# A change to a kernel

A Trainium2 kernel in Tile for eight cores. Each change is traced through the code before it is run; then its result is given, and at the end why.

## The reference

~~~python
import jax, jax.numpy as jnp
from jax import lax
import numpy as np
D_MODEL = 1024
BATCH = 1
SEQ = 512
DEPTH = 1
MEM_LEN = 256
CONV_WIDTH = 512
CONV_K = 3
HG_HEADS = 4
HG_F = 128
HG_I = 128
HG_QK = HG_HEADS * HG_F
HG_WIDTH = HG_HEADS * HG_I
HG_CHUNK = 32
MEM_HEADS = 4
MEM_HEAD_DIM = 128
MEM_WIDTH = MEM_HEADS * MEM_HEAD_DIM
N_BRANCH = 3
BRANCH_WIDTH = 512
D_FF = 4 * D_MODEL
ALPHA = (2.0 * DEPTH) ** 0.25
BETA = (8.0 * DEPTH) ** -0.25
LN_EPS = 1e-5
RMS_EPS = 1e-6
IN_SPLITS = (CONV_WIDTH, CONV_WIDTH, CONV_WIDTH, HG_QK, HG_QK, HG_WIDTH, HG_WIDTH, MEM_WIDTH, D_MODEL, D_MODEL, D_MODEL)
IN_COLS = sum(IN_SPLITS)
kernel_name = "hybrid_conv_hgrn2_memattn_postnorm"
def _layer_norm(x, g, b):
    xf = x.astype(jnp.float32)
    mu = jnp.mean(xf, axis=-1, keepdims=True)
    var = jnp.mean(jnp.square(xf - mu), axis=-1, keepdims=True)
    y = (xf - mu) * lax.rsqrt(var + LN_EPS) * g.astype(jnp.float32) + b.astype(jnp.float32)
    return y.astype(x.dtype)
def _short_conv_mixer(gate_b, gate_c, h, conv_w):
    u = gate_c * h
    seq = u.shape[1]
    u_pad = jnp.pad(u, ((0, 0), (CONV_K - 1, 0), (0, 0)))
    y = u_pad[:, 0:seq] * conv_w[0]
    for tap in range(1, CONV_K):
        y = y + u_pad[:, tap:tap + seq] * conv_w[tap]
    return gate_b * y
def _hgrn2_mixer(q, f_logit, i, g, lb, norm_w):
    bsz, seq, _ = q.shape
    n_chunk = seq // HG_CHUNK
    f32 = jnp.float32
    fl = f_logit.astype(f32)
    lb = lb.astype(f32)
    sig = jax.nn.sigmoid(fl)
    log_f = jnp.log(lb + (1.0 - lb) * sig)
    k = (1.0 - lb) * jax.nn.sigmoid(-fl)
    def to_chunks(t, d):
        return t.reshape(bsz, n_chunk, HG_CHUNK, HG_HEADS, d).transpose(0, 3, 1, 2, 4)
    qc = to_chunks(jax.nn.silu(q.astype(f32)), HG_F)
    kc = to_chunks(k, HG_F)
    vc = to_chunks(i.astype(f32), HG_I)
    bc = jnp.cumsum(to_chunks(log_f, HG_F), axis=3)
    b_ref = bc[:, :, :, HG_CHUNK // 2 - 1:HG_CHUNK // 2, :]
    b_last = bc[:, :, :, -1:, :]
    causal = jnp.tril(jnp.ones((HG_CHUNK, HG_CHUNK), dtype=bool))
    scores = jnp.einsum('bhntf,bhnsf->bhnts', qc * jnp.exp(bc - b_ref), kc * jnp.exp(b_ref - bc))
    scores = jnp.where(causal, scores, 0.0)
    o_intra = jnp.einsum('bhnts,bhnsv->bhntv', scores, vc)
    q_in = qc * jnp.exp(bc)
    k_out = kc * jnp.exp(b_last - bc)
    decay = jnp.exp(b_last[:, :, :, 0, :])
    def step(state, xs):
        q_n, k_n, v_n, dec_n = xs
        o_n = jnp.einsum('bhtf,bhfv->bhtv', q_n, state)
        state = dec_n[..., None] * state + jnp.einsum('bhsf,bhsv->bhfv', k_n, v_n)
        return state, o_n
    xs = (jnp.moveaxis(q_in, 2, 0), jnp.moveaxis(k_out, 2, 0), jnp.moveaxis(vc, 2, 0), jnp.moveaxis(decay, 2, 0))
    init = jnp.zeros((bsz, HG_HEADS, HG_F, HG_I), f32)
    _, o_inter = lax.scan(step, init, xs)
    o = o_intra + jnp.moveaxis(o_inter, 0, 2)
    o = o.transpose(0, 2, 3, 1, 4).reshape(bsz, seq, HG_HEADS, HG_I)
    o = o * lax.rsqrt(jnp.mean(o * o, axis=-1, keepdims=True) + RMS_EPS) * norm_w.astype(f32)
    o = o.reshape(bsz, seq, HG_WIDTH) * jax.nn.silu(g.astype(f32))
    return o.astype(q.dtype)
def _memory_attention(q, mem_k, mem_v):
    bsz, seq, _ = q.shape
    qh = q.reshape(bsz, seq, MEM_HEADS, MEM_HEAD_DIM)
    kh = mem_k.reshape(bsz, MEM_LEN, MEM_HEADS, MEM_HEAD_DIM)
    vh = mem_v.reshape(bsz, MEM_LEN, MEM_HEADS, MEM_HEAD_DIM)
    s = jnp.einsum('bthd,bmhd->bhtm', qh, kh).astype(jnp.float32) * (MEM_HEAD_DIM ** -0.5)
    p = jax.nn.softmax(s, axis=-1).astype(vh.dtype)
    o = jnp.einsum('bhtm,bmhd->bthd', p, vh)
    return o.reshape(bsz, seq, MEM_WIDTH)
def _hybrid_layer(x, mem, lb, w_in, conv_w, hg_norm_w, w_mem_k, w_mem_v, w_branch, b_gate, w_o,
                  ln1_g, ln1_b, w_up, w_down, ln2_g, ln2_b):
    bsz, seq, _ = x.shape
    proj = jnp.einsum('bsd,dc->bsc', x, w_in)
    split_idx = [int(v) for v in np.cumsum(IN_SPLITS)[:-1]]
    cb, cc, ch, hq, hf, hi, hg, mq, ga, gb, gc = jnp.split(proj, split_idx, axis=-1)
    y_a = _short_conv_mixer(cb, cc, ch, conv_w)
    y_b = _hgrn2_mixer(hq, hf, hi, hg, lb, hg_norm_w)
    y_c = _memory_attention(mq, jnp.einsum('bmd,dw->bmw', mem, w_mem_k), jnp.einsum('bmd,dw->bmw', mem, w_mem_v))
    b_ga, b_gb, b_gc = jnp.split(b_gate, N_BRANCH, axis=-1)
    merged = (jax.nn.sigmoid(ga + b_ga) * jnp.einsum('bsw,wd->bsd', y_a, w_branch[0])
              + jax.nn.sigmoid(gb + b_gb) * jnp.einsum('bsw,wd->bsd', y_b, w_branch[1])
              + jax.nn.sigmoid(gc + b_gc) * jnp.einsum('bsw,wd->bsd', y_c, w_branch[2]))
    mixed = jnp.einsum('bsd,de->bse', merged, w_o)
    x = _layer_norm(ALPHA * x + mixed, ln1_g, ln1_b)
    h = jnp.square(jax.nn.relu(jnp.einsum('bsd,df->bsf', x, w_up)))
    x = _layer_norm(ALPHA * x + jnp.einsum('bsf,fd->bsd', h, w_down), ln2_g, ln2_b)
    return x
def setup_float32(seed: int = 0) -> dict:
    key = jax.random.key(0)
    ks = jax.random.split(key, 20)
    nrm = jax.random.normal
    f32 = jnp.float32
    return {
        'x': nrm(ks[0], (BATCH, SEQ, D_MODEL), f32),
        'mem': nrm(ks[1], (BATCH, MEM_LEN, D_MODEL), f32),
        'lower_bounds': 0.02 * nrm(ks[2], (DEPTH, HG_QK), f32),
        'w_in': nrm(ks[3], (DEPTH, D_MODEL, IN_COLS), f32) * D_MODEL ** -0.5,
        'conv_w': nrm(ks[4], (DEPTH, CONV_K, CONV_WIDTH), f32) * CONV_K ** -0.5,
        'hg_norm_w': 1.0 + 0.02 * nrm(ks[5], (DEPTH, HG_I), f32),
        'w_mem_k': nrm(ks[6], (DEPTH, D_MODEL, MEM_WIDTH), f32) * D_MODEL ** -0.5,
        'w_mem_v': nrm(ks[7], (DEPTH, D_MODEL, MEM_WIDTH), f32) * (D_MODEL ** -0.5 * BETA),
        'w_branch': nrm(ks[8], (DEPTH, N_BRANCH, BRANCH_WIDTH, D_MODEL), f32) * (BRANCH_WIDTH ** -0.5 * BETA),
        'b_gate': 0.02 * nrm(ks[9], (DEPTH, N_BRANCH * D_MODEL), f32),
        'w_o': nrm(ks[10], (DEPTH, D_MODEL, D_MODEL), f32) * (D_MODEL ** -0.5 * BETA),
        'ln1_g': 1.0 + 0.02 * nrm(ks[11], (DEPTH, D_MODEL), f32),
        'ln1_b': 0.02 * nrm(ks[12], (DEPTH, D_MODEL), f32),
        'w_up': nrm(ks[13], (DEPTH, D_MODEL, D_FF), f32) * (D_MODEL ** -0.5 * BETA),
        'w_down': nrm(ks[14], (DEPTH, D_FF, D_MODEL), f32) * (D_FF ** -0.5 * BETA),
        'ln2_g': 1.0 + 0.02 * nrm(ks[15], (DEPTH, D_MODEL), f32),
        'ln2_b': 0.02 * nrm(ks[16], (DEPTH, D_MODEL), f32),
    }
def reference_float32(x, mem, lower_bounds, w_in, conv_w, hg_norm_w, w_mem_k, w_mem_v, w_branch, b_gate, w_o,
              ln1_g, ln1_b, w_up, w_down, ln2_g, ln2_b):
    lb_soft = jax.nn.softmax(lower_bounds.astype(jnp.float32), axis=0)
    lb_all = jnp.cumsum(lb_soft, axis=0) - lb_soft[0:1]
    for layer in range(DEPTH):
        x = _hybrid_layer(x, mem, lb_all[layer], w_in[layer], conv_w[layer], hg_norm_w[layer],
                          w_mem_k[layer], w_mem_v[layer], w_branch[layer], b_gate[layer], w_o[layer],
                          ln1_g[layer], ln1_b[layer], w_up[layer], w_down[layer], ln2_g[layer], ln2_b[layer])
    return x
_drawn_inputs = setup_float32
def setup_float32(seed=0):
    import zlib
    import numpy as np
    out = dict(_drawn_inputs(seed))
    spreads = {}
    factors = {'mem': 6.068,
     'hg_norm_w': 64.0,
     'w_mem_k': 6.932,
     'w_mem_v': 5.81,
     'b_gate': 8.0,
     'ln1_g': 7.595,
     'ln1_b': 7.854,
     'ln2_g': 8.165,
     'ln2_b': 8.173}
    for name, (base, spread) in spreads.items():
        noise = np.random.default_rng([zlib.crc32(name.encode()), seed]).standard_normal(out[name].shape)
        drawn = base * np.exp(spread * noise) if base else spread * noise
        out[name] = __import__('jax').numpy.asarray(drawn.astype(out[name].dtype))
    for name, factor in factors.items():
        out[name] = (out[name] * factor).astype(out[name].dtype)
    return out
def setup_inputs():
    return {k: jnp.asarray(v).astype(jnp.bfloat16) for k, v in setup_float32(0).items()}
def reference(**inputs):
    out = reference_float32(**{k: v.astype(jnp.float32) for k, v in inputs.items()})
    return jax.tree.map(lambda v: v.astype(jnp.bfloat16), out)
~~~

## The kernel

This version passes the check below. Parts that the changes do not touch are left out, as marked.

~~~python
import concourse.bass as bass
import concourse.tile as tile
from concourse import mybir
from concourse.masks import make_identity
ALL = ("core_a", "core_b", "hbm")
ALPHA = 2.0 ** 0.25
LN_EPS = 1e-5
RMS_EPS = 1e-6
AF = mybir.ActivationFunctionType
OP = mybir.AluOpType
F32 = mybir.dt.float32
BF = mybir.dt.bfloat16
U16 = mybir.dt.uint16
AX = mybir.AxisListType
def input_shard_spec():
    return {
        "conv_w": (None, None, ALL),
        "w_mem_k": (None, None, ("core_a", "core_b")),
        "w_mem_v": (None, None, ("core_a", "core_b")),
        "w_branch": (None, None, None, ALL),
        "w_o": (None, None, ALL),
        "w_up": (None, None, ALL),
        "w_down": (None, ALL, None),
    }
def kernel(tc, ins, outs):
    nc = tc.nc
    PE, ACT, DVE, POOL, SP = nc.tensor, nc.scalar, nc.vector, nc.gpsimd, nc.sync
    ET = mybir.EngineType
# ... lines 29 to 31 left out
    o_cb, o_cc, o_ch, o_q, o_f, o_i, o_g, o_mq, o_ga = 0, 512, 1024, 1536, 2048, 2560, 3072, 3584, 4096
    with tc.sbuf_pool(name="sb", bufs=1) as sb, tc.sbuf_pool(name="tfp", bufs=12) as ctx_tf, \
# ... lines 34 to 36 left out
        def T(shape, dt, name):
            return sb.tile(shape, dt, name=name)
        def TF(shape, dt, name):
            return ctx_tf.tile(shape, dt, name="tf")
        def P(shape=(128, 512), dt=F32):
            return pp.tile(list(shape), dt, name="ps")
        ev_a = T([128, 8, 256], BF, "ev_a")
        ev_b = T([128, 8, 256], BF, "ev_b")
        ev_c = T([128, 8, 256], BF, "ev_c")
        ev_m = [T([128, 8, 128], BF, f"ev_m{q}") for q in range(4)]
        zall = T([128, 8, 514], BF, "zall")
        ev_z = [zall[:, :, 2 + 128 * q:130 + 128 * q] for q in range(4)]
        ev_s = [T([128, 2, 256], BF, f"ev_s{h}") for h in range(2)]
        ev_p = [T([128, 1026], BF, f"ev_p{t}") for t in range(3)] + [T([128, 2, 514], BF, "ev_p3")]
        ev_pp = [e[:] for e in ev_p[:3]] + [ev_p[3][:, i, :] for i in range(2)]
        ev_oo = [T([128, 8, 256], BF, f"ev_oo{i}") for i in range(2)]
        ev_o = [ev_oo[t // 2][64 * (t % 2):64 * (t % 2) + 64, :, :] for t in range(4)]
        recv = [ev_a[:], ev_b[:], ev_c[:]] + [e[:] for e in ev_m] + ev_z + [e[0:16, :, :] for e in ev_s] + ev_pp + ev_o
        x_sb = T([128, 4, 1024], BF, "x_sb")
        for t in range(4):
            (ACT if t % 2 else SP).dma_start(out=x_sb[:, t, :], in_=x[t * 128:(t + 1) * 128, :])
        ACT.preload_act_table_set("natural_log_exp_and_others")
        warm = T([128, 512], BF, "warm")
        DVE.memset(warm[:], 0.0)
        ident = T([128, 128], BF, "ident")
        make_identity(nc, ident[:])
        scanm = T([128, 512], BF, "scanm")
        POOL.memset(scanm[:], 1.0)
        POOL.memset(scanm[:].rearrange("p (n c) -> p n c", c=128)[:, :, 0:1], 0.0)
        KV = T([128, 2, 640], BF, "KV")
        POOL.memset(KV[:], 0.0)
        xT = T([128, 8, 512], BF, "xT")
        pidg = POOL.partition_id()
        nw_b = T([128, 1], BF, "nw_b")
        POOL.dma_start(out=nw_b[:], in_=ins["hg_norm_w"][0].rearrange("(p o) -> p o", o=1))
# ... lines 72 to 75 left out
        POOL.dma_start(out=bg_b[:], in_=ins["b_gate"][0].rearrange("(b c) -> c b", b=3)[bass.ds(pidg * 128, 128), :])
        cmask = T([128, 4, 32], BF, "cmask")
        POOL.memset(cmask[:], 1.0)
        POOL.affine_select(out=cmask[:], in_=cmask[:], pattern=[[32, 4], [1, 32]], compare_op=OP.is_ge,
                           fill=0.0, base=0, channel_multiplier=-1)
# ... lines 81 to 93 left out
        with tc.collective(replica_groups=groups, shared_outs=recv, sems=len(recv)) as cc, \
# ... lines 95 to 97 left out
            s_m, s_z, s_s, s_p, s_o = sem[3:7], sem[7:11], sem[11:13], sem[13:18], sem[18:22]
            def bcast(dst, src, sem, **kw):
                dst = dst[tuple([slice(None)] * len(dst.shape))]
                inc = cc.remote_dma_broadcast_einops(dst, src, remote_sem=sem, **kw)
                cc.wait_inc(sem, inc, acquire=[dst])
# ... lines 103 to 106 left out
            pidt = PE.partition_id()
            def wcol(name, pieces):
                n = sum(p[1] for p in pieces)
                w = T([128, 8, n], BF, name)
                c = 0
                for off, k in pieces:
                    SP.dma_start(out=w[:, :, c:c + k],
                                 in_=w_in[:, bass.ds(off, k)].rearrange("(k p) n -> p k n", p=128))
                    c += k
                return w
            wf = wcol("wf", [(hd * 128 + o_f, 128)])
            wq = wcol("wq", [(hd * 128 + o_q, 128)])
            wi = wcol("wi", [(hd * 128 + o_i, 128)])
            wgg = wcol("wgg", [(hd * 128 + o_g, 128)])
            wcv = wcol("wcv", [(pid * 64 + o_cb, 64), (pid * 64 + o_cc, 64), (pid * 64 + o_ch, 64)])
            mem_sb = T([128, 2, 1024], BF, "mem_sb")
            SP.dma_start(out=mem_sb[:], in_=mem.rearrange("(t p) d -> p t d", p=128))
            wk = T([128, 8, 128], BF, "wk")
            wv = T([128, 8, 128], BF, "wv")
            def wmem(w, nm):
                SP.dma_start(out=w[:], in_=ins[nm][0].rearrange("(p k) n -> p k n", k=8))
            wmq = wcol("wmq", [(hd * 128 + o_mq, 128)])
            wmem(wk, "w_mem_k")
            wmem(wv, "w_mem_v")
# ... lines 131 to 144 left out
            wdn = T([128, 4, 1024], BF, "wdn")
            gbo = T([128, 2, 128], BF, "gbo")
            gb2r = T([4, 2, 256], BF, "gb2r")
            def late_loads(which):
                if which == 0:
                    DVE.memset(wo[0:1, 0, 0:1], 0.0)
                    SP.dma_start(out=wo[:], in_=ins["w_o"][0].rearrange("(r p) c -> p r c", p=128))
                    SP.dma_start(out=wup[:, :, 0:256], in_=ins["w_up"][0][:, 0:256].rearrange("(r p) c -> p r c", p=128))
                elif which == 1:
                    DVE.memset(wup[0:1, 0, 256:257], 0.0)
                    SP.dma_start(out=wup[:, :, 256:512], in_=ins["w_up"][0][:, 256:512].rearrange("(r p) c -> p r c", p=128))
                elif which == 2:
                    DVE.memset(gbo[0:1, 0, 0:1], 0.0)
                    for i, nm in enumerate(("g", "b")):
                        SP.dma_start(out=gbo[:, i, :], in_=ins["ln1_" + nm][0][bass.ds(pid * 128, 128)]
                                     .rearrange("(o d) -> o d", o=1).to_broadcast([128, 128]))
                        SP.dma_start(out=gb2r[:, i, :], in_=ins["ln2_" + nm][0].rearrange("(c d) -> c d", c=4))
                else:
                    DVE.memset(wdn[0:1, 0, 0:1], 0.0)
                    SP.dma_start(out=wdn[:], in_=ins["w_down"][0].rearrange("(r p) c -> p r c", p=128))
            pw_ = P()
            for _ in range(6):
                PE.matmul(pw_[:], lhsT=warm[:, 0:128], rhs=warm[:], start=True, stop=True)
            for t in range(4):
                p = P((128, 1024), BF)
                for k in range(8):
                    PE.transpose(p[:, k * 128:(k + 1) * 128], x_sb[:, t, k * 128:(k + 1) * 128], ident[:])
                for kk in range(2):
                    o = xT[:, 4 * kk:4 * kk + 4, t * 128:(t + 1) * 128]
                    i_ = p[:, kk * 512:(kk + 1) * 512].rearrange("p (k t) -> p k t", k=4)
                    if kk:
                        ACT.copy(out=o, in_=i_)
                    else:
                        DVE.tensor_copy(out=o, in_=i_)
            own = bass.ds((pidt % 2) * 256, 256)
            ownv = bass.ds((pidv % 2) * 256, 256)
            def proj(w, m=128):
                p = P()
                for k in range(8):
                    PE.matmul(p[:m, :], lhsT=w[:, k, 0:m], rhs=xT[:, k, :], start=(k == 0), stop=(k == 7))
                return p
            def proj_own(w):
                p = P((128, 256))
                for k in range(8):
                    PE.matmul(p[:], lhsT=w[:, k, :], rhs=xT[:, k, own], start=(k == 0), stop=(k == 7))
                return p
            fc = TF([128, 512], F32, "fc")
            pf = proj(wf)
            DVE.tensor_scalar(out=fc[:], in0=pf[:], scalar1=-44.0, scalar2=None, op0=OP.max)
            ef = TF([128, 512], F32, "ef")
            ACT.activation(out=ef[:], in_=fc[:], func=AF.Exp, scale=-1.0)
            Lf = TF([128, 512], F32, "Lf")
            ACT.activation(out=Lf[:], in_=ef[:], func=AF.Ln, bias=1.0)
            cs = TF([128, 512], F32, "cs")
            DVE.tensor_tensor_scan(out=cs[:], data0=scanm[:], data1=Lf[:], initial=0.0, op0=OP.mult, op1=OP.add)
            fL = TF([128, 512], F32, "fL")
            POOL.tensor_tensor(out=fL[:], in0=fc[:], in1=Lf[:], op=OP.add)
            pq = proj_own(wq)
            eq = TF([128, 256], F32, "eq")
            ACT.activation(out=eq[:], in_=pq[:], func=AF.Exp, scale=-1.0)
            DVE.tensor_scalar(out=eq[:], in0=eq[:], scalar1=1.5e19, scalar2=None, op0=OP.min)
            csv = cs[:].rearrange("p (n c) -> p n c", c=32)
            Rr = csv[:, :, 15:16]
            d1 = TF([128, 512], F32, "d1")
            DVE.tensor_tensor(out=d1[:].rearrange("p (n c) -> p n c", c=32), in0=csv,
                              in1=Rr.to_broadcast([128, 16, 32]), op=OP.subtract)
# ... lines 211 to 262 left out
            ACT.activation(out=eg[:], in_=pgg[:], func=AF.Exp, scale=-1.0)
            def proj_cv(c):
                p = P((128, 256))
                for k in range(8):
                    for h in range(2):
                        PE.matmul(p[64 * h:64 * h + 64, :], lhsT=wcv[:, k, 64 * c:64 * c + 64],
                                  rhs=xT[:, k, 256 * h:256 * h + 256], start=(k == 0), stop=(k == 7))
                return p
            pch = proj_cv(2)
            pcc = proj_cv(1)
            pcb = proj_cv(0)
            pkT = P(dt=BF)
            for b in range(3):
                PE.transpose(pkT[:, b * 128:(b + 1) * 128], kb[:, b, :], ident[:])
            kbT = T([128, 3, 128], BF, "kbT")
            DVE.tensor_copy(out=kbT[:], in_=pkT[:, 0:384].rearrange("p (b f) -> p b f", b=3))
            DVE.tensor_scalar(out=eg[:], in0=eg[:], scalar1=1.5e19, scalar2=None, op0=OP.min)
            ch = TF([128, 256], F32, "ch")
            ACT.copy(out=ch[:], in_=pch[:])
            cb = TF([128, 256], F32, "cb")
            ACT.copy(out=cb[:], in_=pcb[:])
            pS = P((128, 256))
            for b in range(2):
# ... lines 286 to 308 left out
            def tap(k):
                DVE.scalar_tensor_tensor(out=ca[:], in0=upad[:, k:k + 256], scalar=cw[:, k:k + 1], in1=ca[:],
                                         op0=OP.mult, op1=OP.add)
# ... lines 312 to 323 left out
            for k2 in range(2):
                o = memT[:, 4 * k2:4 * k2 + 4, :]
                i_ = mp[k2][:].rearrange("p (j m) -> p j m", j=4)
                if k2:
                    ACT.copy(out=o, in_=i_)
                else:
                    DVE.tensor_copy(out=o, in_=i_)
            ACT.activation(out=eg[:], in_=eg[:], func=AF.Ln, bias=1.0)
            ACT.activation(out=eg[:], in_=eg[:], func=AF.Exp, scale=-1.0)
            pmq = proj_own(wmq)
            mq = T([128, 256], BF, "mq")
            tap(1)
            tap(2)
            ya = T([128, 256], BF, "ya")
            DVE.tensor_tensor(out=ya[:], in0=cb[:], in1=ca[:], op=OP.mult)
            bcast(ev_a, ya[:], s_a, repeat="R p f -> S p R f")
            DVE.tensor_scalar(out=mq[:], in0=pmq[:], scalar1=128.0 ** -0.5, scalar2=None, op0=OP.mult)
            gs = TF([128, 256], F32, "gs")
            DVE.scalar_tensor_tensor(out=gs[:], in0=pgg[:], scalar=nw[:, 0:1], in1=eg[:], op0=OP.mult, op1=OP.mult)
            po = P((128, 256))
            for b in range(2):
                PE.matmul(po[:, b * 128:(b + 1) * 128], lhsT=vi[:, bass.ds((pidt % 2) * 2 + b, 1), :].rearrange("p o v -> p (o v)"),
                          rhs=Am[:, b, :], start=(b == 0), stop=False, skip_group_check=True)
            for b in range(2):
                PE.matmul(po[:, b * 128:(b + 1) * 128], lhsT=Sall[:, bass.ds((pidt % 2) * 2 + b, 1), :].rearrange("p o v -> p (o v)"),
                          rhs=qb[:, b, :], start=False, stop=(b == 1), skip_group_check=True)
            pk = P((128, 256))
            for k in range(8):
                PE.matmul(pk[:], lhsT=wk[:, k, :], rhs=memT[:, k, :], start=(k == 0), stop=(k == 7))
            o2 = T([128, 256], BF, "o2")
            ACT.activation(out=o2[:], in_=po[:], func=AF.Square)
            KT = T([128, 256], BF, "KT")
            DVE.tensor_copy(out=KT[:], in_=pk[:])
            og = TF([128, 256], F32, "og")
            DVE.tensor_tensor(out=og[:], in0=po[:], in1=gs[:], op=OP.mult)
            pv_ = P((128, 256))
            def values(t):
                for k in range(8):
                    PE.matmul(pv_[:, t * 128:(t + 1) * 128], lhsT=memT[:, k, t * 128:(t + 1) * 128], rhs=wv[:, k, :],
                              start=(k == 0), stop=(k == 7))
# ... lines 364 to 376 left out
            for t in range(2):
                DVE.reduce_max(out=mx[t][:], in_=pA[t][:], axis=AX.X, negate=True)
                ACT.activation(out=pe[:, t, :], in_=pA[t][:], func=AF.Exp, bias=mx[t][:], accum_out=sm[:, t:t + 1])
            ACT.preload_act_table_set("sigmoid_and_others")
            yb = T([128, 256], BF, "yb")
            DVE.tensor_tensor(out=yb[:], in0=og[:], in1=rl[:], op=OP.mult)
            bcast(ev_b, yb[:], s_b, repeat="R p f -> S p R f")
            POOL.tensor_copy(out=wa[64:128, :, :], in_=wa[0:64, :, :])
            DVE.reciprocal(out=sm[:], in_=sm[:])
            Dn = T([128, 2, 128], BF, "Dn")
            for t in range(2):
                DVE.tensor_scalar(out=Dn[:, t, :], in0=ident[:], scalar1=sm[:, t:t + 1], scalar2=None, op0=OP.mult)
            def tok(h):
                return slice(256 * h, 256 * h + 256)
            gate = T([128, 3, 512], BF, "gate")
            def gates(b, h):
                p = P((128, 256))
                for k in range(8):
                    PE.matmul(p[:], lhsT=wg[b][:, k, :], rhs=xT[:, k, tok(h)], start=(k == 0), stop=(k == 7))
                ACT.activation(out=gate[:, b, tok(h)], in_=p[:], func=AF.Sigmoid, bias=bg[:, b:b + 1])
# ... lines 397 to 441 left out
            DVE.tensor_copy(out=zall[:, :, 0:2], in_=pgt[:].rearrange("p (i k) -> p k i", i=2))
            cgb = T([128, 4, 128], BF, "cgb")
            POOL.memset(cgb[:], 0.0)
            g1o = T([128, 1], F32, "g1o")
            DVE.tensor_copy(out=g1o[:], in_=zall[:, bass.ds(pidv, 1), 0:1].rearrange("p o i -> p (o i)"))
            pab = [None] * 4
            pcs = [None] * 4
            mab = [T([128, 128], BF, f"mab{q}") for q in range(4)]
            def branch_ab(c):
                for r in range(8):
                    for h in range(2):
                        PE.matmul(pab[c + 2 * h][:, 0, :], lhsT=wa[64 * h:64 * h + 64, r, :],
                                  rhs=ev_a[64 * h:64 * h + 64, r, 128 * c:128 * c + 128], start=(r == 0), stop=(r == 7))
                for h in range(2):
                    for hh in range(4):
                        PE.matmul(pab[c + 2 * h][:, 1, :], lhsT=wb[:, hh, :], rhs=ev_b[:, 2 * hh + h, 128 * c:128 * c + 128],
                                  start=(hh == 0), stop=(hh == 3))
            def merge_ab(q):
                m2 = TF([128, 2, 128], BF, "m2")
                DVE.tensor_tensor(out=m2[:], in0=pab[q][:], in1=gate[:, 0:2, 128 * q:128 * q + 128], op=OP.mult)
                DVE.tensor_tensor(out=mab[q][:], in0=m2[:, 0, :], in1=m2[:, 1, :], op=OP.add)
            def branch_c(q):
                h, c = q // 2, q % 2
                p = P((128, 128))
                for hh in range(4):
                    PE.matmul(p[:], lhsT=wc[:, hh, :], rhs=ev_c[:, 2 * hh + h, 128 * c:128 * c + 128],
                              start=(hh == 0), stop=(hh == 3))
                mb = T([128, 128], BF, f"mb{q}")
                DVE.tensor_tensor(out=mb[:], in0=p[:], in1=gate[:, 2, 128 * q:128 * q + 128], op=OP.mult)
                DVE.tensor_tensor(out=mb[:], in0=mb[:], in1=mab[q][:], op=OP.add)
                bcast(ev_m[q], mb[:], s_m[q], repeat="R p f -> S p R f")
# ... lines 473 to 477 left out
            def mix(q):
                tq = slice(128 * q, 128 * q + 128)
                pw = P((128, 128))
                for r in range(8):
                    PE.matmul(pw[:], lhsT=wo[:, r, :], rhs=ev_m[q][:, r, :], start=(r == 0), stop=(r == 7))
                DVE.scalar_tensor_tensor(out=z[:, tq], in0=xT[:, bass.ds(pidv, 1), tq].rearrange("p o t -> p (o t)"),
                                         scalar=ALPHA, in1=pw[:], op0=OP.mult, op1=OP.add)
                DVE.tensor_scalar(out=zg[:, tq], in0=z[:, tq], scalar1=g1o[:], scalar2=None, op0=OP.mult)
                bcast(ev_z[q], zg[:, tq], s_z[q], repeat="R p f -> S p R f")
                ACT.activation(out=z2[:, tq], in_=z[:, tq], func=AF.Square)
            def stats(h):
                pst = P((128, 256))
                PE.matmul(pst[:], lhsT=e01[:, 0, :], rhs=z[:, tok(h)], start=True, stop=False)
                PE.matmul(pst[:], lhsT=e01[:, 1, :], rhs=z2[:, tok(h)], start=False, stop=True)
                DVE.tensor_copy(out=st[h][:, 0, :], in_=pst[:2, :])
                DVE.tensor_tensor(out=st[h][:, 1, :], in0=pst[:2, :], in1=st[h][:, 0, :], op=OP.subtract)
                bcast(ev_s[h][0:16, :, :], st[h][:], s_s[h], repeat="R p h f -> S (p R) h f")
            def tokmajor(h):
                pzt = P((128, 256), BF)
                for t2 in range(2):
                    t = 2 * h + t2
                    PE.transpose(pzt[:, t2 * 128:(t2 + 1) * 128], z[:, t * 128:(t + 1) * 128], ident[:])
                ACT.copy(out=zt[:, 2 * h:2 * h + 2, :], in_=pzt[:].rearrange("p (t d) -> p t d", t=2))
            for q in range(4):
                pab[q] = P((128, 2, 128))
            branch_ab(0)
            branch_ab(1)
            merge_ab(0)
            merge_ab(1)
            branch_c(0)
            branch_c(1)
            late_loads(1)
            gates(0, 1)
            gates(1, 1)
            merge_ab(2)
            merge_ab(3)
# ... lines 514 to 519 left out
            branch_c(3)
            tokmajor(0)
            late_loads(2)
            hT = T([128, 4, 512], BF, "hT")
            r2 = T([128, 4], F32, "r2")
            ab = T([128, 2, 128], F32, "ab")
            xn = T([128, 4, 128], F32, "xn")
            xr = x_sb
            POOL.memset(xr[:], 0.0)
            pu = [[None] * 4 for _ in range(2)]
            corrL = T([128, 512], BF, "corrL")
            def up(h, m):
                pu[h][m] = P()
                for r in range(8):
                    lo = 2 if h else 0
                    PE.matmul(pu[h][m][:, lo:258], lhsT=wup[:, r, m * 128:(m + 1) * 128],
                              rhs=zall[:, r, 256 * h + lo:256 * h + 258], start=(r == 0), stop=(r == 7), skip_group_check=True)
                if h == 0:
                    ACT.copy(out=cgb[:, m, :].rearrange("p (i c) -> p i c", c=32)[:, 0:2, 0:1],
                             in_=pu[h][m][:, 0:2].unsqueeze(2))
            def corr(m):
                p = P((128, 128), BF)
                PE.transpose(p[:], cgb[:, m, :], ident[:])
                ACT.copy(out=corrL[:, m * 128:(m + 1) * 128], in_=p[:])
            xst = [None] * 2
            def up_stats(h):
                ptm = P((128, 4))
                pst = P((128, 512))
                for i in range(2):
                    for hl in range(2):
                        PE.matmul(pst[:, i * 256:(i + 1) * 256], lhsT=sel[:, i, :], rhs=ev_s[h][:, hl, :],
                                  start=(hl == 0), stop=(hl == 1))
                for t2 in range(2):
                    for hl in range(2):
                        PE.matmul(ptm[:, 2 * t2:2 * t2 + 2], lhsT=ev_s[h][:, hl, t2 * 128:(t2 + 1) * 128],
                                  rhs=sel[:, :, 0], start=(hl == 0), stop=(hl == 1))
                var = TF([64, 256], F32, "var")
                ACT.activation(out=var[:], in_=pst[0:64, 0:256], func=AF.Square)
                DVE.tensor_scalar(out=corrR[h][0:1, :], in0=pst[0:1, 0:256], scalar1=-1.0, scalar2=None, op0=OP.mult)
                DVE.tensor_tensor(out=var[:], in0=pst[0:64, 256:512], in1=var[:], op=OP.subtract)
                DVE.tensor_scalar(out=var[:], in0=var[:], scalar1=0.0, scalar2=None, op0=OP.max)
                ACT.activation(out=var[:], in_=var[:], func=AF.Ln, bias=eps_r[0:64, 1:2])
                ACT.activation(out=corrR[h][32:33, :], in_=var[32:33, :], func=AF.Exp, scale=0.5)
                tm = T([128, 2, 2], F32, f"tm{h}")
                DVE.tensor_copy(out=tm[:], in_=ptm[:].rearrange("p (t i) -> p t i", i=2))
                xst[h] = tm
            def residual(h):
                tm = xst[h]
                vt = T([128, 2, 2], F32, f"vt{h}")
                DVE.tensor_tensor(out=vt[:, :, 0:1], in0=tm[:, :, 0:1], in1=tm[:, :, 0:1], op=OP.mult)
                DVE.tensor_tensor(out=vt[:, :, 0:1], in0=tm[:, :, 1:2], in1=vt[:, :, 0:1], op=OP.subtract)
                DVE.tensor_scalar(out=vt[:, :, 0:1], in0=vt[:, :, 0:1], scalar1=0.0, scalar2=LN_EPS,
                                  op0=OP.max, op1=OP.add)
                ACT.activation(out=vt[:, :, 1:2], in_=vt[:, :, 0:1], func=AF.Ln)
                ACT.activation(out=vt[:, :, 1:2], in_=vt[:, :, 1:2], func=AF.Exp, scale=-0.5)
                DVE.reciprocal(out=r2[:, 2 * h:2 * h + 2].unsqueeze(2), in_=vt[:, :, 0:1])
                for t2 in range(2):
                    t = 2 * h + t2
                    POOL.tensor_scalar(out=xn[:, t, :], in0=zt[:, t, :], scalar1=tm[:, t2, 0:1],
                                       scalar2=vt[:, t2, 1:2], op0=OP.subtract, op1=OP.mult)
                POOL.tensor_tensor(out=xn[:, 2 * h:2 * h + 2, :], in0=xn[:, 2 * h:2 * h + 2, :],
                                   in1=ab[:, 0, :].unsqueeze(1).to_broadcast([128, 2, 128]), op=OP.mult)
                POOL.tensor_tensor(out=xr[:, 2 * h:2 * h + 2, bass.ds(pidg * 128, 128)], in0=xn[:, 2 * h:2 * h + 2, :],
                                   in1=ab[:, 1, :].unsqueeze(1).to_broadcast([128, 2, 128]), op=OP.add)
            def up_end(h, m):
                PE.matmul(pu[h][m][:, 2:258], lhsT=corrL[:, m * 128:(m + 1) * 128], rhs=corrR[h][:], start=False, stop=True,
                          skip_group_check=True)
                ru = TF([128, 256], F32, "ru")
                ACT.activation(out=ru[:], in_=pu[h][m][:, 2:258], func=AF.Relu)
                if m % 2:
                    ACT.activation(out=hT[:, m, tok(h)], in_=ru[:], func=AF.Square)
                else:
                    DVE.tensor_tensor(out=hT[:, m, tok(h)], in0=ru[:], in1=ru[:], op=OP.mult)
            up(0, 0)
            up(0, 1)
            mix(2)
            mix(3)
            stats(1)
            late_loads(3)
            up_stats(0)
            corr(0)
            up(0, 2)
            corr(1)
            up_end(0, 0)
            up(0, 3)
            corr(2)
            up_end(0, 1)
            tokmajor(1)
            POOL.tensor_scalar(out=ab[:], in0=gbo[:], scalar1=ALPHA, scalar2=None, op0=OP.mult)
            residual(0)
            up(1, 0)
            corr(3)
            up_end(0, 2)
            up(1, 1)
            up_end(0, 3)
            up_stats(1)
            up(1, 2)
            up_end(1, 0)
            up(1, 3)
            for m in (1, 2, 3):
                up_end(1, m)
            residual(1)
            R16 = T([128, 16], BF, "R16")
            mR = T([128, 64], BF, "mR")
            DVE.tensor_reduce(out=R16[:], in_=ident[:].rearrange("q (r p) -> q p r", p=16), axis=AX.X, op=OP.add)
            for c in range(4):
                DVE.tensor_copy(out=sumR[:, c, :].rearrange("q (p c) -> q p c", c=4)[:, :, c:c + 1], in_=R16[:].unsqueeze(2))
            DVE.tensor_scalar(out=mR[:].rearrange("q (p c) -> q p c", c=4), in0=R16[:].unsqueeze(2).to_broadcast([128, 16, 4]),
                              scalar1=-1.0 / 1024, scalar2=None, op0=OP.mult)
            E4 = T([4, 128], BF, "E4")
            DVE.tensor_copy(out=E4[:].rearrange("q (p c) -> q p c", c=4), in_=ident[0:4, 0:4].unsqueeze(1).to_broadcast([4, 32, 4]))
            part = [T([128, 1026], BF, f"part{t}") for t in range(3)] + [T([128, 2, 514], BF, "part3")]
            rs = T([128, 4, 4], F32, "rs")
            def down(t, between=None):
                if t < 3:
                    pieces = [(0, 512, part[t][:, 0:512]), (512, 512, part[t][:, 512:1024])]
                else:
                    pieces = [(0, 512, part[3][:, 0, 0:512]), (512, 256, part[3][:, 1, 0:256]), (768, 256, part[3][:, 1, 256:512])]
                for i, (c0, n, o) in enumerate(pieces):
                    if i and between:
                        between()
                        between = None
                    p = P((128, n))
                    for m in range(4):
                        PE.matmul(p[:], lhsT=hT[:, m, t * 128:(t + 1) * 128], rhs=wdn[:, m, c0:c0 + n],
                                  start=(m == 0), stop=(m == 3))
                    DVE.scalar_tensor_tensor(out=o, in0=p[:], scalar=r2[:, t:t + 1], in1=xr[:, t, c0:c0 + n],
                                             op0=OP.mult, op1=OP.add, accum_out=rs[:, t, i:i + 1])
                    if t == 3 and i == 0:
                        DVE.tensor_copy(out=part[3][:, 0, 512:514], in_=rs[:, 3, 0:2])
                        bcast(ev_pp[3], part[3][:, 0, :], s_p[3], rearrange="R (S p) d -> S (R p) d")
                if t < 3:
                    DVE.tensor_copy(out=part[t][:, 1024:1026], in_=rs[:, t, 0:2])
                    bcast(ev_pp[t], part[t][:], s_p[t], rearrange="R (S p) d -> S (R p) d")
                else:
                    DVE.tensor_copy(out=part[3][:, 1, 512:514], in_=rs[:, 3, 1:3])
                    bcast(ev_pp[4], part[3][:, 1, :], s_p[4], rearrange="R (S p) d -> S (R p) d")
# ... lines 657 to 669 left out
                def quarter(c):
                    for i, t in enumerate(tiles):
                        PE.matmul(y[64 * i:64 * i + 64, :], lhsT=sumR[:, c, :], rhs=col(t, 256 * c, 256),
                                  start=(c == 0), stop=(c == 3))
                def mean(j):
                    for i in range(len(tiles)):
                        PE.matmul(pmu[64 * i:64 * i + 64, :], lhsT=mR[:], rhs=sums[i][j], start=(j == 0), stop=(j == nsum - 1))
# ... lines 677 to 697 left out
            def ln2b(tiles, n, yg, rstd):
                yo = T([n, 256], BF, f"yo{tiles[0]}")
                DVE.scalar_tensor_tensor(out=yo[:], in0=yg[:], scalar=rstd[:], in1=gb2[0:n, 1, :], op0=OP.mult, op1=OP.add)
                for i, t in enumerate(tiles):
                    bcast(ev_o[t], yo[64 * i:64 * i + 64, :], s_o[t], repeat="R p f -> S p R f")
            ov = out.rearrange("(t r p) (c d) -> t (p c) r d", t=4, r=8, c=4)
            def store(t):
                (ACT if t % 2 else SP).dma_start(out=ov[t], in_=ev_o[t])
            POOL.memset(rs[:], 0.0)
            down(0)
            gb2 = T([128, 2, 256], BF, "gb2")
            pg2 = P()
            for i in range(2):
                PE.matmul(pg2[:, i * 256:(i + 1) * 256], lhsT=E4[:], rhs=gb2r[:, i, :], start=True, stop=True)
            ACT.copy(out=gb2[:], in_=pg2[:].rearrange("p (i d) -> p i d", i=2))
            down(1)
            down(2)
            ra, la = red([0, 1]), []
# ... lines 716 to 724 left out
~~~

## The check

Each version is built for the chip and then run in the instruction-level simulator with its race detector on. The run must end, and the outputs must be finite and agree with the reference within bounds. A version can fail by a data race, a semaphore race, a deadlock, NaN or inf, wrong values, a read of memory that it has not written, or a refusal by the build. The simulator fills memory that was never written with NaN and refuses most reads of bytes that still belong to an earlier tile. Tile gives a tile its slot at its first write; tiles of one tag take their slots in the order in which the code first writes them, while other ready work may be reordered; a deadlock over slots is found when the kernel is built.

## Change 1, to the kernel above

~~~diff
--- before.py
+++ after.py
@@ -52,9 +52,9 @@
         ev_oo = [T([128, 8, 256], BF, f"ev_oo{i}") for i in range(2)]
         ev_o = [ev_oo[t // 2][64 * (t % 2):64 * (t % 2) + 64, :, :] for t in range(4)]
         recv = [ev_a[:], ev_b[:], ev_c[:]] + [e[:] for e in ev_m] + ev_z + [e[0:16, :, :] for e in ev_s] + ev_pp + ev_o
-        x_sb = T([128, 4, 1024], BF, "x_sb")
+        x_sb = [T([128, 2, 1024], BF, f"x_sb{h}") for h in range(2)]
         for t in range(4):
-            (ACT if t % 2 else SP).dma_start(out=x_sb[:, t, :], in_=x[t * 128:(t + 1) * 128, :])
+            (ACT if t % 2 else SP).dma_start(out=x_sb[t // 2][:, t % 2, :], in_=x[t * 128:(t + 1) * 128, :])
         ACT.preload_act_table_set("natural_log_exp_and_others")
         warm = T([128, 512], BF, "warm")
         DVE.memset(warm[:], 0.0)
@@ -118,7 +118,7 @@
             wq = wcol("wq", [(hd * 128 + o_q, 128)])
             wi = wcol("wi", [(hd * 128 + o_i, 128)])
             wgg = wcol("wgg", [(hd * 128 + o_g, 128)])
-            wcv = wcol("wcv", [(pid * 64 + o_cb, 64), (pid * 64 + o_cc, 64), (pid * 64 + o_ch, 64)])
+            wcv = wcol("wcv", [(pid * 64 + o_ch, 64), (pid * 64 + o_cc, 64), (pid * 64 + o_cb, 64)])
             mem_sb = T([128, 2, 1024], BF, "mem_sb")
             SP.dma_start(out=mem_sb[:], in_=mem.rearrange("(t p) d -> p t d", p=128))
             wk = T([128, 8, 128], BF, "wk")
@@ -149,10 +149,11 @@
                 if which == 0:
                     DVE.memset(wo[0:1, 0, 0:1], 0.0)
                     SP.dma_start(out=wo[:], in_=ins["w_o"][0].rearrange("(r p) c -> p r c", p=128))
-                    SP.dma_start(out=wup[:, :, 0:256], in_=ins["w_up"][0][:, 0:256].rearrange("(r p) c -> p r c", p=128))
                 elif which == 1:
-                    DVE.memset(wup[0:1, 0, 256:257], 0.0)
-                    SP.dma_start(out=wup[:, :, 256:512], in_=ins["w_up"][0][:, 256:512].rearrange("(r p) c -> p r c", p=128))
+                    DVE.memset(wup[0:1, 0, 0:1], 0.0)
+                    for i in range(2):
+                        SP.dma_start(out=wup[:, :, 256 * i:256 * i + 256],
+                                     in_=ins["w_up"][0][:, 256 * i:256 * i + 256].rearrange("(r p) c -> p r c", p=128))
                 elif which == 2:
                     DVE.memset(gbo[0:1, 0, 0:1], 0.0)
                     for i, nm in enumerate(("g", "b")):
@@ -168,7 +169,7 @@
             for t in range(4):
                 p = P((128, 1024), BF)
                 for k in range(8):
-                    PE.transpose(p[:, k * 128:(k + 1) * 128], x_sb[:, t, k * 128:(k + 1) * 128], ident[:])
+                    PE.transpose(p[:, k * 128:(k + 1) * 128], x_sb[t // 2][:, t % 2, k * 128:(k + 1) * 128], ident[:])
                 for kk in range(2):
                     o = xT[:, 4 * kk:4 * kk + 4, t * 128:(t + 1) * 128]
                     i_ = p[:, kk * 512:(kk + 1) * 512].rearrange("p (k t) -> p k t", k=4)
@@ -199,6 +200,11 @@
             DVE.tensor_tensor_scan(out=cs[:], data0=scanm[:], data1=Lf[:], initial=0.0, op0=OP.mult, op1=OP.add)
             fL = TF([128, 512], F32, "fL")
             POOL.tensor_tensor(out=fL[:], in0=fc[:], in1=Lf[:], op=OP.add)
+            rs = T([128, 4, 4], F32, "rs")
+            POOL.memset(rs[:], 0.0)
+            xr = x_sb
+            for h in range(2):
+                POOL.memset(xr[h][:], 0.0)
             pq = proj_own(wq)
             eq = TF([128, 256], F32, "eq")
             ACT.activation(out=eq[:], in_=pq[:], func=AF.Exp, scale=-1.0)
@@ -268,12 +274,12 @@
                         PE.matmul(p[64 * h:64 * h + 64, :], lhsT=wcv[:, k, 64 * c:64 * c + 64],
                                   rhs=xT[:, k, 256 * h:256 * h + 256], start=(k == 0), stop=(k == 7))
                 return p
-            pch = proj_cv(2)
+            pch = proj_cv(0)
             pcc = proj_cv(1)
-            pcb = proj_cv(0)
             pkT = P(dt=BF)
             for b in range(3):
                 PE.transpose(pkT[:, b * 128:(b + 1) * 128], kb[:, b, :], ident[:])
+            pcb = proj_cv(2)
             kbT = T([128, 3, 128], BF, "kbT")
             DVE.tensor_copy(out=kbT[:], in_=pkT[:, 0:384].rearrange("p (b f) -> p b f", b=3))
             DVE.tensor_scalar(out=eg[:], in0=eg[:], scalar1=1.5e19, scalar2=None, op0=OP.min)
@@ -332,14 +338,9 @@
             ACT.activation(out=eg[:], in_=eg[:], func=AF.Exp, scale=-1.0)
             pmq = proj_own(wmq)
             mq = T([128, 256], BF, "mq")
+            DVE.tensor_scalar(out=mq[:], in0=pmq[:], scalar1=128.0 ** -0.5, scalar2=None, op0=OP.mult)
             tap(1)
             tap(2)
-            ya = T([128, 256], BF, "ya")
-            DVE.tensor_tensor(out=ya[:], in0=cb[:], in1=ca[:], op=OP.mult)
-            bcast(ev_a, ya[:], s_a, repeat="R p f -> S p R f")
-            DVE.tensor_scalar(out=mq[:], in0=pmq[:], scalar1=128.0 ** -0.5, scalar2=None, op0=OP.mult)
-            gs = TF([128, 256], F32, "gs")
-            DVE.scalar_tensor_tensor(out=gs[:], in0=pgg[:], scalar=nw[:, 0:1], in1=eg[:], op0=OP.mult, op1=OP.mult)
             po = P((128, 256))
             for b in range(2):
                 PE.matmul(po[:, b * 128:(b + 1) * 128], lhsT=vi[:, bass.ds((pidt % 2) * 2 + b, 1), :].rearrange("p o v -> p (o v)"),
@@ -354,8 +355,9 @@
             ACT.activation(out=o2[:], in_=po[:], func=AF.Square)
             KT = T([128, 256], BF, "KT")
             DVE.tensor_copy(out=KT[:], in_=pk[:])
-            og = TF([128, 256], F32, "og")
-            DVE.tensor_tensor(out=og[:], in0=po[:], in1=gs[:], op=OP.mult)
+            ya = T([128, 256], BF, "ya")
+            DVE.tensor_tensor(out=ya[:], in0=cb[:], in1=ca[:], op=OP.mult)
+            bcast(ev_a, ya[:], s_a, repeat="R p f -> S p R f")
             pv_ = P((128, 256))
             def values(t):
                 for k in range(8):
@@ -378,6 +380,10 @@
                 DVE.reduce_max(out=mx[t][:], in_=pA[t][:], axis=AX.X, negate=True)
                 ACT.activation(out=pe[:, t, :], in_=pA[t][:], func=AF.Exp, bias=mx[t][:], accum_out=sm[:, t:t + 1])
             ACT.preload_act_table_set("sigmoid_and_others")
+            gs = TF([128, 256], F32, "gs")
+            DVE.scalar_tensor_tensor(out=gs[:], in0=pgg[:], scalar=nw[:, 0:1], in1=eg[:], op0=OP.mult, op1=OP.mult)
+            og = TF([128, 256], F32, "og")
+            DVE.tensor_tensor(out=og[:], in0=po[:], in1=gs[:], op=OP.mult)
             yb = T([128, 256], BF, "yb")
             DVE.tensor_tensor(out=yb[:], in0=og[:], in1=rl[:], op=OP.mult)
             bcast(ev_b, yb[:], s_b, repeat="R p f -> S p R f")
@@ -447,15 +453,16 @@
             pab = [None] * 4
             pcs = [None] * 4
             mab = [T([128, 128], BF, f"mab{q}") for q in range(4)]
-            def branch_ab(c):
+            def branch_a(c):
                 for r in range(8):
                     for h in range(2):
                         PE.matmul(pab[c + 2 * h][:, 0, :], lhsT=wa[64 * h:64 * h + 64, r, :],
                                   rhs=ev_a[64 * h:64 * h + 64, r, 128 * c:128 * c + 128], start=(r == 0), stop=(r == 7))
-                for h in range(2):
-                    for hh in range(4):
-                        PE.matmul(pab[c + 2 * h][:, 1, :], lhsT=wb[:, hh, :], rhs=ev_b[:, 2 * hh + h, 128 * c:128 * c + 128],
-                                  start=(hh == 0), stop=(hh == 3))
+            def branch_b(q):
+                h, c = q // 2, q % 2
+                for hh in range(4):
+                    PE.matmul(pab[q][:, 1, :], lhsT=wb[:, hh, :], rhs=ev_b[:, 2 * hh + h, 128 * c:128 * c + 128],
+                              start=(hh == 0), stop=(hh == 3))
             def merge_ab(q):
                 m2 = TF([128, 2, 128], BF, "m2")
                 DVE.tensor_tensor(out=m2[:], in0=pab[q][:], in1=gate[:, 0:2, 128 * q:128 * q + 128], op=OP.mult)
@@ -500,13 +507,17 @@
                 ACT.copy(out=zt[:, 2 * h:2 * h + 2, :], in_=pzt[:].rearrange("p (t d) -> p t d", t=2))
             for q in range(4):
                 pab[q] = P((128, 2, 128))
-            branch_ab(0)
-            branch_ab(1)
+            branch_a(0)
+            branch_b(0)
             merge_ab(0)
+            branch_a(1)
+            branch_b(1)
             merge_ab(1)
             branch_c(0)
             branch_c(1)
             late_loads(1)
+            branch_b(2)
+            branch_b(3)
             gates(0, 1)
             gates(1, 1)
             merge_ab(2)
@@ -520,23 +531,34 @@
             branch_c(3)
             tokmajor(0)
             late_loads(2)
+            R16 = T([128, 16], BF, "R16")
+            mR = T([128, 64], BF, "mR")
+            DVE.tensor_reduce(out=R16[:], in_=ident[:].rearrange("q (r p) -> q p r", p=16), axis=AX.X, op=OP.add)
+            for c in range(4):
+                DVE.tensor_copy(out=sumR[:, c, :].rearrange("q (p c) -> q p c", c=4)[:, :, c:c + 1], in_=R16[:].unsqueeze(2))
+            DVE.tensor_scalar(out=mR[:].rearrange("q (p c) -> q p c", c=4), in0=R16[:].unsqueeze(2).to_broadcast([128, 16, 4]),
+                              scalar1=-1.0 / 1024, scalar2=None, op0=OP.mult)
+            E4 = T([4, 128], BF, "E4")
+            DVE.tensor_copy(out=E4[:].rearrange("q (p c) -> q p c", c=4), in_=ident[0:4, 0:4].unsqueeze(1).to_broadcast([4, 32, 4]))
             hT = T([128, 4, 512], BF, "hT")
             r2 = T([128, 4], F32, "r2")
             ab = T([128, 2, 128], F32, "ab")
             xn = T([128, 4, 128], F32, "xn")
-            xr = x_sb
-            POOL.memset(xr[:], 0.0)
             pu = [[None] * 4 for _ in range(2)]
             corrL = T([128, 512], BF, "corrL")
-            def up(h, m):
-                pu[h][m] = P()
-                for r in range(8):
-                    lo = 2 if h else 0
-                    PE.matmul(pu[h][m][:, lo:258], lhsT=wup[:, r, m * 128:(m + 1) * 128],
-                              rhs=zall[:, r, 256 * h + lo:256 * h + 258], start=(r == 0), stop=(r == 7), skip_group_check=True)
-                if h == 0:
-                    ACT.copy(out=cgb[:, m, :].rearrange("p (i c) -> p i c", c=32)[:, 0:2, 0:1],
-                             in_=pu[h][m][:, 0:2].unsqueeze(2))
+            def up(q, ms):
+                h, lo = q // 2, 2 + 128 * (q % 2)
+                for m in ms:
+                    if q % 2 == 0:
+                        pu[h][m] = P()
+                    e = 2 if q == 0 else 0
+                    for r in range(8):
+                        PE.matmul(pu[h][m][:, lo - e:lo + 128], lhsT=wup[:, r, m * 128:(m + 1) * 128],
+                                  rhs=zall[:, r, 128 * q + 2 - e:128 * q + 130], start=(r == 0), stop=(r == 7),
+                                  skip_group_check=True)
+                    if e:
+                        ACT.copy(out=cgb[:, m, :].rearrange("p (i c) -> p i c", c=32)[:, 0:2, 0:1],
+                                 in_=pu[h][m][:, 0:2].unsqueeze(2))
             def corr(m):
                 p = P((128, 128), BF)
                 PE.transpose(p[:], cgb[:, m, :], ident[:])
@@ -579,7 +601,7 @@
                                        scalar2=vt[:, t2, 1:2], op0=OP.subtract, op1=OP.mult)
                 POOL.tensor_tensor(out=xn[:, 2 * h:2 * h + 2, :], in0=xn[:, 2 * h:2 * h + 2, :],
                                    in1=ab[:, 0, :].unsqueeze(1).to_broadcast([128, 2, 128]), op=OP.mult)
-                POOL.tensor_tensor(out=xr[:, 2 * h:2 * h + 2, bass.ds(pidg * 128, 128)], in0=xn[:, 2 * h:2 * h + 2, :],
+                POOL.tensor_tensor(out=xr[h][:, :, bass.ds(pidg * 128, 128)], in0=xn[:, 2 * h:2 * h + 2, :],
                                    in1=ab[:, 1, :].unsqueeze(1).to_broadcast([128, 2, 128]), op=OP.add)
             def up_end(h, m):
                 PE.matmul(pu[h][m][:, 2:258], lhsT=corrL[:, m * 128:(m + 1) * 128], rhs=corrR[h][:], start=False, stop=True,
@@ -590,46 +612,45 @@
                     ACT.activation(out=hT[:, m, tok(h)], in_=ru[:], func=AF.Square)
                 else:
                     DVE.tensor_tensor(out=hT[:, m, tok(h)], in0=ru[:], in1=ru[:], op=OP.mult)
-            up(0, 0)
-            up(0, 1)
+            POOL.tensor_scalar(out=ab[:], in0=gbo[:], scalar1=ALPHA, scalar2=None, op0=OP.mult)
+            up(0, (0, 1))
+            up_stats(0)
+            up(0, (2, 3))
+            corr(0)
+            corr(1)
+            up(1, (0, 1))
             mix(2)
+            up_end(0, 0)
             mix(3)
+            up_end(0, 1)
+            up(1, (2,))
             stats(1)
             late_loads(3)
-            up_stats(0)
-            corr(0)
-            up(0, 2)
-            corr(1)
-            up_end(0, 0)
-            up(0, 3)
             corr(2)
-            up_end(0, 1)
+            corr(3)
+            up(1, (3,))
+            up_end(0, 2)
             tokmajor(1)
-            POOL.tensor_scalar(out=ab[:], in0=gbo[:], scalar1=ALPHA, scalar2=None, op0=OP.mult)
+            up_end(0, 3)
             residual(0)
-            up(1, 0)
-            corr(3)
-            up_end(0, 2)
-            up(1, 1)
-            up_end(0, 3)
+            up(2, (0, 1))
             up_stats(1)
-            up(1, 2)
+            up(2, (2, 3))
+            gb2 = T([128, 2, 256], BF, "gb2")
+            pg2 = P()
+            for i in range(2):
+                PE.matmul(pg2[:, i * 256:(i + 1) * 256], lhsT=E4[:], rhs=gb2r[:, i, :], start=True, stop=True)
+            ACT.copy(out=gb2[:], in_=pg2[:].rearrange("p (i d) -> p i d", i=2))
+            up(3, (0,))
             up_end(1, 0)
-            up(1, 3)
-            for m in (1, 2, 3):
-                up_end(1, m)
             residual(1)
-            R16 = T([128, 16], BF, "R16")
-            mR = T([128, 64], BF, "mR")
-            DVE.tensor_reduce(out=R16[:], in_=ident[:].rearrange("q (r p) -> q p r", p=16), axis=AX.X, op=OP.add)
-            for c in range(4):
-                DVE.tensor_copy(out=sumR[:, c, :].rearrange("q (p c) -> q p c", c=4)[:, :, c:c + 1], in_=R16[:].unsqueeze(2))
-            DVE.tensor_scalar(out=mR[:].rearrange("q (p c) -> q p c", c=4), in0=R16[:].unsqueeze(2).to_broadcast([128, 16, 4]),
-                              scalar1=-1.0 / 1024, scalar2=None, op0=OP.mult)
-            E4 = T([4, 128], BF, "E4")
-            DVE.tensor_copy(out=E4[:].rearrange("q (p c) -> q p c", c=4), in_=ident[0:4, 0:4].unsqueeze(1).to_broadcast([4, 32, 4]))
+            up(3, (1,))
+            up_end(1, 1)
+            up(3, (2,))
+            up_end(1, 2)
+            up(3, (3,))
+            up_end(1, 3)
             part = [T([128, 1026], BF, f"part{t}") for t in range(3)] + [T([128, 2, 514], BF, "part3")]
-            rs = T([128, 4, 4], F32, "rs")
             def down(t, between=None):
                 if t < 3:
                     pieces = [(0, 512, part[t][:, 0:512]), (512, 512, part[t][:, 512:1024])]
@@ -643,7 +664,7 @@
                     for m in range(4):
                         PE.matmul(p[:], lhsT=hT[:, m, t * 128:(t + 1) * 128], rhs=wdn[:, m, c0:c0 + n],
                                   start=(m == 0), stop=(m == 3))
-                    DVE.scalar_tensor_tensor(out=o, in0=p[:], scalar=r2[:, t:t + 1], in1=xr[:, t, c0:c0 + n],
+                    DVE.scalar_tensor_tensor(out=o, in0=p[:], scalar=r2[:, t:t + 1], in1=xr[t // 2][:, t % 2, c0:c0 + n],
                                              op0=OP.mult, op1=OP.add, accum_out=rs[:, t, i:i + 1])
                     if t == 3 and i == 0:
                         DVE.tensor_copy(out=part[3][:, 0, 512:514], in_=rs[:, 3, 0:2])
@@ -703,13 +724,7 @@
             ov = out.rearrange("(t r p) (c d) -> t (p c) r d", t=4, r=8, c=4)
             def store(t):
                 (ACT if t % 2 else SP).dma_start(out=ov[t], in_=ev_o[t])
-            POOL.memset(rs[:], 0.0)
             down(0)
-            gb2 = T([128, 2, 256], BF, "gb2")
-            pg2 = P()
-            for i in range(2):
-                PE.matmul(pg2[:, i * 256:(i + 1) * 256], lhsT=E4[:], rhs=gb2r[:, i, :], start=True, stop=True)
-            ACT.copy(out=gb2[:], in_=pg2[:].rearrange("p (i d) -> p i d", i=2))
             down(1)
             down(2)
             ra, la = red([0, 1]), []
~~~

### Trace

1. Hunks in order.
- `x_sb` becomes two tiles of [128, 2, 1024]; loads, transposes, `xr` and `down` index `[t // 2][:, t % 2]`.
- `wcv` columns are reordered to ch, cc, cb, and the `proj_cv` arguments follow; `pcb` moves behind the `pkT` transposes.
- Both `wup` DMAs move to `late_loads(1)`.
- The `rs` and `xr` memsets move up beside `fL`.
- `mq` moves up; `ya` with its broadcast, `gs` and `og` move down.
- `branch_ab` splits into `branch_a(c)` and `branch_b(q)`.
- `R16`, `mR`, `sumR`, `E4` and `gb2` move up.
- `up(h, m)` becomes `up(q, ms)`, 128 tokens at a time; `ab` and the up-phase calls are reordered.

2. `x_sb`. Tile t goes to half t // 2, row t % 2: t=0 to (0,0), t=2 to (1,0), t=3 to (1,1). The transposes read the same pairs. `POOL.memset(xr[h][:], 0.0)` comes after the transposes in program order, so it is a tracked write-after-read on the same tiles. `residual(h)` writes `xr[h][:, :, bass.ds(pidg * 128, 128)]`, shape [128, 2, 128], equal to the `xn` slice. `down` reads row t % 2. Every byte is written before it is read. Any `x_sb` use inside omitted lines cannot be seen.

3. `wcv`. The columns are now ch 0:64, cc 64:128, cb 128:192. `pch = proj_cv(0)` reads 0:64, `pcc` 64:128 and `pcb = proj_cv(2)` 128:192. The names agree.

4. `wup`. Does anything read it before `late_loads(1)`? The printed readers are in `up`, first called well after. The memset touches element [0,0,0], then the DMA of columns 0:256 overwrites it and the second fills 256:512. All 512 columns are written.

5. `rs`. The zero fill is traced before every `accum_out=rs[:, t, i:i + 1]` and the copies out of `rs`. The Pool engine writes SBUF only, which is legal. Closed by order on the one tile.

6. `ya`, `gs`, `og`. `mq` reads `pmq`, written just above. `ya` reads `cb` and `ca` after `tap(2)`. `gs` reads `pgg` and `eg`, and `og` reads `po` and `gs`, both before `yb`. The cost is that `pgg` and `po` keep their PSUM banks through the softmax. Printed tiles alive there are `pgg`, `po`, `pv_`, `pA[0]` and `pA[1]`, five banks, with `pk` released by `KT`. Lines 364 to 376 may add some and are left out; the pool's depth is left out too. The printed lines show no cycle.

7. `branch_a` and `branch_b`. `pab[q]` is [128, 2, 128] fp32, 1 KiB, in a bank of its own. `branch_a(0)` finishes 0:128 of `pab[0]` and `pab[2]`; `branch_b(0)` then starts on 128:256 with `start=(hh == 0)`. By the Trainium skill's PSUM page, `first_mm` clears the written bits of the whole 2 KiB bank but leaves data alone. Does a later matmul add to columns 0:128? None does: `merge_ab` only reads them. `branch_b(2)` and `branch_b(3)` precede `merge_ab(2)` and `merge_ab(3)`. Harmless here, though the same question has to be put to `up`.

8. `up`, first trip. `up(0, (0, 1))`: h=0, lo=2, e=2. `pu[0][0] = P()` is [128, 512] fp32, exactly one bank. The r loop writes columns 0:130 from `zall` 0:130, `start` at r=0. Afterwards the bits of 0:130 are set on all four quadrants. `cgb` takes columns 0:2.
Later, `up(1, (0, 1))`: h=0, lo=130, e=0, no new tile. It writes `pu[0][0][:, 130:258]` from `zall` 130:258, again with `start=(r == 0)`. At r=0 this matmul is `first_mm` in the bank that still holds the unfinished sum at 2:130. The bits of the whole bank go clear, then those of 130:258 are set. Data at 2:130 remain, bits clear.

9. Does anything accumulate onto 2:130 afterwards? `up_end(0, 0)`:
`PE.matmul(pu[h][m][:, 2:258], lhsT=corrL[...], rhs=corrR[h][:], start=False, stop=True, ...)`.
It carries no `first_mm`, so each column follows its bit. Columns 130:258 have it set and get projection plus correction. Columns 2:130 have it clear, so the correction overwrites the projection. The eight-step sum for 128 tokens is lost. In the kernel before, one group covered 0:258 with one start, so the bits of 2:258 stayed set until `up_end`.

10. Could order rescue it? Matmuls start and complete in program order, as the TensorE page of the Trainium skill states. Were the scheduler to move the two groups against each other, whichever started second would clear the other's bits, and `up_end` depends on both writers of its columns. One half is lost either way. `skip_group_check=True` suppresses only the group check.

11. Middle and last trips. `up(2, ...)` writes 2:130 of `pu[1][m]` from `zall` 258:386; `up(3, (m,))` writes 130:258 from 386:514 with a new start; `up_end(1, m)` then overwrites 2:130. All eight (h, m) tiles are hit, on tokens 0 to 127 and 256 to 383.

12. Consequence. `ru` is the relu of the correction alone, so `hT` lacks `wup` times z for half the tokens. It remains finite. `down(0)` and `down(2)` take their feed-forward sums from these `hT` columns and the second layer norm carries the error on. That is far beyond rounding.

13. Remaining places. `corr(m)` reads `cgb` after the q=0 copies, since `up(0, (2, 3))` precedes `corr(2)`. `ab` reads `gbo` after `late_loads(2)`. `gb2` reads `E4` and `gb2r`, both written; its two starts fill separate columns that are only read. PSUM in the up phase: four `pu` plus `ptm` and `pst` make six, and one for `corr`, `mix` or `pg2` makes seven of eight banks. For h=1 the first `pu` tiles follow every `up_end(0, m)`. `mix(1)` and `stats(0)` stand in omitted lines.

14. Weighing. The moved loads, memsets and `wcv` order hold on the printed lines; bank pressure around `pgg` and `po` is a possibility only. The second `start` in a bank with an open sum is certain on every schedule, raises no error and leaves finite numbers. The forecast is wrong values, from `up_end` overwriting columns 2:130.

Verdict before the run: it gives wrong values (chance of passing: 3 in 100).

### Result

The version gave wrong values.

~~~text
AssertionError: relative error 6.922285e-01 > 2e-2
assert 0.6922285419940036 < 0.02
~~~

## Trying a fix

Steps 8, 9 and 11 found this fault. The error 6.922285e-01 against 2e-2 is `up_end` overwriting columns 2:130 after the odd `up` restarts the bank. Only the even `q` may start; its clear already covers 130:258. The other split banks (step 7) accumulate nothing afterwards.

~~~diff
--- before.py
+++ after.py
@@ -555,5 +555,5 @@
                     for r in range(8):
                         PE.matmul(pu[h][m][:, lo - e:lo + 128], lhsT=wup[:, r, m * 128:(m + 1) * 128],
-                                  rhs=zall[:, r, 128 * q + 2 - e:128 * q + 130], start=(r == 0), stop=(r == 7),
+                                  rhs=zall[:, r, 128 * q + 2 - e:128 * q + 130], start=(q % 2 == 0 and r == 0), stop=(r == 7),
                                   skip_group_check=True)
                     if e:
~~~

The even trip clears the bank's bits and sets its own columns. The odd trip finds 130:258 clear, overwrites at r=0 and adds for the rest, so `up_end` adds over all of 2:258. The risk is an odd trip queued before its even one; the printed order and the same idiom in `po` speak against it. The run reached the comparison, so a hidden fault could only be another wrong value. A pass is likely. Chance of passing: 93 in 100.

The patched version passed the check.

The pass confirms the cause: the one `start` flag was changed and the wrong values went. The patch cures the fault and gives up none of the reordering or the 128-token pieces; it adds no wait. No printed line shows another place to mend. The moves of change 1 were tested only together, so none is proven alone, and the patched version was not run on a chip.

## Why change 1 failed

The rule is the Trainium skill's, on its PSUM page: a matmul with `first_mm` clears the written bits of its whole 2 KiB bank on the quadrants written and leaves the data, and a later matmul without it overwrites where the bit is clear. Before the change one group with one start covered all columns that `up_end` adds to. The page measured the clearing on trn2 silicon, with no error raised, so a chip would give wrong numbers too (not run).

The trace in hindsight. The forecast was right. Step 9 decided it, on the bit state set down in step 8. Step 10 is false in part: "One half is lost either way." If the two groups were interleaved, the group whose sum was open would lose only the products issued before the other's start and keep the later ones, so the loss need not be the whole product of one half; in the printed order it is columns 2:130, as step 9 says. The patched version settles the doubts of steps 2, 6 and 13 for this check: the moved memsets, the longer life of `pgg` and `po`, and the omitted callers do no harm. Step 6 rested on left-out lines for the pool's depth. Step 1 is false where it says "Both `wup` DMAs move to `late_loads(1)`": only the load of columns 0:256 moves there from `late_loads(0)`, as the load of 256:512 was in `late_loads(1)` already; nothing in the forecast rests on it.

To carry over. While a later `start=False` matmul still has to add to columns already started in a PSUM bank, count the starts per bank and quadrant, whichever group they belong to: on trn2 only the first matmul of the groups open at once there may carry one, with the groups on disjoint columns, or none may if the region was zeroed first.
